# A change to a kernel

A Trainium2 kernel in raw Bass. Each change is traced through the code before it is run; then its result is given, and at the end why.

## The inputs

From the reference program:

~~~python
D_MODEL = 1024
BATCH = 1
SEQ = 256
DEPTH = 2
CHUNK = 64
N_A_LAYERS = DEPTH // 2
N_B_LAYERS = DEPTH - N_A_LAYERS
M_HEADS = 4
M_QK_DIM = D_MODEL // (2 * M_HEADS)
M_V_DIM = D_MODEL // M_HEADS
M_QK_WIDTH = M_HEADS * M_QK_DIM
M_V_WIDTH = M_HEADS * M_V_DIM
M_IN_WIDTH = 2 * M_QK_WIDTH + 2 * M_V_WIDTH + 2 * M_HEADS
GATE_SOFTCAP = 15.0
MH_NORM_EPS = 1e-6
A_HEADS = 16
A_KV_HEADS = 4
A_HEAD_DIM = D_MODEL // A_HEADS
A_GROUP = A_HEADS // A_KV_HEADS
A_KV_WIDTH = A_KV_HEADS * A_HEAD_DIM
WINDOW = 128
WINDOW_CHUNKS = WINDOW // CHUNK
ROPE_THETA = 10000.0
N_EXPERTS = 16
N_GROUPS = 4
EXPERTS_PER_GROUP = N_EXPERTS // N_GROUPS
TOP_K = 2
D_FF_EXPERT = D_MODEL // 2
DN_ALPHA = (2.0 * DEPTH) ** 0.25
DN_BETA = (8.0 * DEPTH) ** -0.25
LN_EPS = 1e-5
kernel_name = 'yoco_mlstm_swa_sink_grouped_moe_deepnorm'
~~~

The reference program's inputs, by name, type and shape:

~~~text
x: float32 [1, 256, 1024]
w_in_a: float32 [1, 1024, 3080]
b_gates_a: float32 [1, 8]
mh_norm_a: float32 [1, 1024]
w_out_a: float32 [1, 1024, 1024]
w_kv_shared: float32 [1024, 512]
w_q_b: float32 [1, 1024, 1024]
sinks_b: float32 [1, 16]
w_out_b: float32 [1, 1024, 1024]
w_router: float32 [1024, 16]
b_router: float32 [16]
w_gu: float32 [2, 16, 1024, 1024]
w_down: float32 [2, 16, 512, 1024]
ln_g: float32 [2, 2, 1024]
ln_b: float32 [2, 2, 1024]
~~~

## The kernel

This version passes the check below. Parts that the changes do not touch are left out, as marked.

~~~python
import concourse.bass as bass
from concourse import mybir
from contextlib import ExitStack
F32 = mybir.dt.float32
I32 = mybir.dt.int32
BF16 = mybir.dt.bfloat16
ACT = mybir.ActivationFunctionType
ALU = mybir.AluOpType
AX_X = mybir.AxisListType.X
SEQ, D = 256, 1024
P = 128
NT = SEQ // P
KC = D // P
HALF = 512
M_HEADS, M_V = 4, 256
# ... lines 16 to 20 left out
EXPERTS, GROUPS, FF = 16, 4, 512
PER_GROUP = EXPERTS // GROUPS
FC = FF // P
SLOTS = 64
BLOCK = 32
GW = 32 + M_HEADS
START = 2
QUADS = EXPERTS // 4
# ... lines 29 to 32 left out
LN_EPS, MH_EPS = 1e-5, 1e-6
LOW = -1.0e30
TAKEN = 2.0e30
RING = 22
U_QK, U_V, U_O, U_WO = 0, 4, 8, 12
U_MOE = [16, 122]
U_KV, U_Q, U_WOB = 112, 114, 118
# ... lines 40 to 43 left out
def build(nc, x, w_in_a, b_gates_a, mh_norm_a, w_out_a, w_kv_shared, w_q_b, sinks_b, w_out_b,
          w_router, b_router, w_gu, w_down, ln_g, ln_b, rope, out):
    ctx = ExitStack()
    with ctx:
        def sb(name, shape, dt=F32):
            return ctx.enter_context(nc.sbuf_tensor(name, shape, dt))
        def sem(name):
            return ctx.enter_context(nc.semaphore(name))
# ... lines 52 to 54 left out
        misc = sb("misc", [P, 8])
        ones, token_no, b_gate, extra_f = misc[:, 0:1], misc[:, 1:2], misc[0:GW, 2:3], misc[:, 4:8]
# ... lines 57 to 63 left out
        hT = sb("hT", [P, KC, SEQ])
        bufA = sb("bufA", [P, 2048])
        bufB = sb("bufB", [P, 2048])
# ... lines 67 to 74 left out
        w_gate = v_shift[:, :, :].rearrange("p t n -> p (t n)")[:, 0:KC * GW].rearrange("p (k n) -> p k n", k=KC)
# ... lines 76 to 80 left out
        tanh_rows = bufC[0:GW, 0:SEQ]
        kdup = bufB[:, 0:1024].rearrange("p (t g d n) -> p t g d n", t=NT, g=A_KV, d=2)
        q_rot = [bufA[:, 0:1024], ring[U_KV % RING][:, 0, :]]
        qT = bufB[:, :].rearrange("p (g c r q) -> p g c r q", g=A_KV, c=SEQ // CHUNK, r=2)
        kT = bufC[:, 0:1024].rearrange("p (g n) -> p g n", g=A_KV)
        v_tok = bufC[:, 1024:1536].rearrange("p (t n) -> p t n", t=NT)
# ... lines 87 to 92 stand in the diff
        pickg = bufC[:, 512:768].rearrange("p (t e s) -> p t e s", t=NT, e=4)
        pick1 = bufC[:, 0:256].rearrange("p (t e s) -> p t e s", t=NT, e=2)
        pickg1 = bufC[:, 512:768].rearrange("p (t e s) -> p t e s", t=NT, e=2)
        ye1 = bufB[:, 0:D]
        xe1 = bufB[:, 1024:2048].rearrange("p (k s) -> p k s", k=KC)
# ... lines 98 to 116 left out
        extra = sb("extra", [P, 2], I32)
        ln = st[:, 0:40].rearrange("p (t n) -> p t n", t=NT)
        count = st[:, 0:64]
        d_free, d_sum, d_step, d_in = [st[:, 64 + 8 * n:72 + 8 * n].rearrange("p (m t) -> p m t", t=NT) for n in range(4)]
        d_old = st[:, 128:160]
        dest = sb("dest", [P, QUADS, NT])
        pb = [ctx.enter_context(nc.psum_tensor(f"pb{n}", [P, HALF], F32)) for n in range(8)]
        ring_in = [sem(f"ring_in{n}") for n in range(RING)]
        freed = sem("freed")
        x_in = [sem(f"x_in{t}") for t in range(NT)]
        gates_w_in, params_in = sem("gates_w_in"), sem("params_in")
        rows_in, rows_part, rows_ready = sem("rows_in"), sem("rows_part"), sem("rows_ready")
        gate_zero = sem("gate_zero")
        consts = sem("consts")
        turned = sem("turned")
        hT_dve, hT_act = sem("hT_dve"), sem("hT_act")
# ... lines 133 to 143 left out
        mix_done = sem("mix_done")
        ln_rows, ln_std_in, ln_std, ln_ready = sem("ln_rows"), sem("ln_std_in"), sem("ln_std"), sem("ln_ready")
        logits, rt_exp_in, rt_exp, chosen, placed, lists = (
            sem("logits"), sem("rt_exp_in"), sem("rt_exp"), sem("chosen"), sem("placed"), sem("lists"))
        pick_ready, pickg_ready = sem("pick_ready"), sem("pickg_ready")
        x_got, x_sb = sem("x_got"), sem("x_sb")
        table_done = sem("table_done")
        silu_done, he_ready = sem("silu_done"), sem("he_ready")
        heT_sb, back_sb = sem("heT_sb"), sem("back_sb")
# ... lines 153 to 162 stand in the diff
        sc_done, mx_ready, e_done, es_done, pn_ready, pT_done, pT_sb, pv_done, outT_sb = (
            sem("sc_done"), sem("mx_ready"), sem("e_done"), sem("es_done"), sem("pn_ready"), sem("pT_done"),
# ... lines 165 to 167 left out
        stored = sem("stored")
        block = ctx.enter_context(nc.Block())
# ... lines 170 to 176 stand in the diff
        def _(sp):
            def free_slot(i):
                if i >= RING:
                    sp.wait_ge(freed, i - RING + 1)
                if i == U_KV + RING:
                    sp.wait_ge(qT_done, 4)
            def load(i0, src):
                v = src.rearrange("(q p j) n -> p q j n", p=P, j=2)
                for q in range(src.shape[0] // 256):
                    buf, got = slot(i0 + q)
                    free_slot(i0 + q)
                    sp.dma_start(buf[:, :, :], v[:, q]).then_inc(got, 16)
            def load_down(i0, src):
                v = src.rearrange("(p q j) n -> p q j n", q=2, j=2)
                for q in range(2):
                    buf, got = slot(i0 + q)
                    free_slot(i0 + q)
                    sp.dma_start(buf[:, :, :], v[:, q]).then_inc(got, 16)
            def load_by_head(i0, src):
                v = src.rearrange("(k p) n -> p k n", p=P)
                for q in range(4):
                    buf, got = slot(i0 + q)
                    free_slot(i0 + q)
                    sp.dma_start(buf[:, :, :], v[:, 2 * q:2 * q + 2, :]).then_inc(got, 16)
            def spill(l):
                s = ov[l]
                sp.wait_ge(lists, l + 1)
                rounds = sp.value_load(extra[0:1, l:l + 1], min_val=0, max_val=3)
                with sp.If(rounds > 0):
                    sp.wait_ge(s["dve"], 1)
                    with sp.Fori(0, rounds) as j:
                        with sp.Fori(0, EXPERTS) as e:
                            n0 = (j * EXPERTS + e) * (KC + FC)
                            for k in range(KC + FC):
                                sp.wait_ge(s["w_used"], n0 + (k + START))
                                kk = k if k < KC else k - KC
                                if k < KC:
                                    src = w_gu[l, bass.ds(e, 1), kk // 2 * 256:(kk // 2 + 1) * 256, :].rearrange(
                                        "a (p j) n -> j (a p) n", j=2)[kk % 2]
# ... lines 216 to 230 stand in the diff
            load(u_gu(0, 0), w_gu[0, ORDER[0]])
            for u in range(EXPERTS):
                if u + 1 < EXPERTS:
                    load(u_gu(0, u + 1), w_gu[0, ORDER[u + 1]])
                load_down(u_dn(0, u), w_down[0, ORDER[u]])
            for q in range(2):
                buf, got = slot(U_KV + q)
                free_slot(U_KV + q)
                sp.dma_start(buf[:, :, :].rearrange("p a (b n) -> p (a b) n", b=2).rearrange("p (a j) n -> p a j n", j=2),
                             w_kv_shared.rearrange("(a p j) n -> p a j n", p=P, j=2)[:, 2 * q:2 * q + 2]).then_inc(got, 16)
# ... lines 241 to 251 left out
            for t in range(NT):
                for c in range(2):
                    sp.wait_ge(ln_ready, 2 * (3 * NT + t) + c + 1)
                    sp.dma_start(out[0, t * P:(t + 1) * P, c * HALF:(c + 1) * HALF],
                                 h[:, t, c * HALF:(c + 1) * HALF]).then_inc(stored, 16)
            sp.wait_ge(stored, 16 * 2 * NT)
        NCONST = 11
        @block.gpsimd
        def _(pool):
            nc.gpsimd.memset(ones[:, :], 1.0).then_inc(consts, 1)
            nc.gpsimd.memset(ident[:, :], 0.0).then_inc(consts, 1)
            pool.wait_ge(consts, 2)
            nc.gpsimd.affine_select(out=ident[:, :], in_=ident[:, :], compare_op=ALU.not_equal, fill=1.0, base=0,
                                    pattern=[[-1, P]], channel_multiplier=1).then_inc(consts, 1)
            nc.gpsimd.affine_select(out=tri[:, :], in_=ones[:, 0:1].to_broadcast([P, P]), compare_op=ALU.is_ge, fill=0.0, base=0,
                                    pattern=[[1, P]], channel_multiplier=-1).then_inc(consts, 1)
            nc.gpsimd.memset(slot_no[:, :, :], -1.0e6).then_inc(consts, 1)
            nc.gpsimd.iota(rank16[:, :], pattern=[[-1, EXPERTS]], base=EXPERTS, channel_multiplier=0,
                           allow_small_or_imprecise_dtypes=True).then_inc(consts, 1)
            pool.wait_ge(consts, 6)
# ... lines 272 to 310 left out
        def _(pe):
            mm = nc.tensor.matmul
            def need(i):
                pe.wait_ge(ring_in[i % RING], landed(i))
            def rows_of(src, t, k):
                return src[:, t, k // 2 * 256:(k // 2 + 1) * 256].rearrange("p (n j) -> p j n", j=2)[:, k % 2]
            def turn(src, n, t, j, bank0):
# ... lines 318 to 321 left out
                last.then_inc(turned, 1)
            def stay_awake(bank, n):
                for _ in range(n):
                    mm(pb[bank][:, :], ident[:, :], ident[:, 0:1].to_broadcast([P, HALF]), start=True, stop=True)
            def turn_h(n, ln_no, t, bank0):
                for j in range(2):
                    pe.wait_ge(ln_ready, 2 * (NT * ln_no + t) + j + 1)
                    turn(h, n, t, j, bank0)
            def wait_hT(n, t):
                pe.wait_ge(hT_act, 3 * n + t + 2)
                if t:
                    pe.wait_ge(hT_dve, n + 1)
            def project(i0, t, c, bank, done, between={}, frees=False):
                for k in range(KC):
# ... lines 336 to 341 left out
                    if frees and k == 0:
                        last.then_inc(freed, 1)
                    if t == 1 and c == 1 and k in (1, 3, 5):
                        last.then_inc(freed, 1)
                last.then_inc(done, 1)
            def bcast_row(bank, row, c):
                return mm(pb[bank][:, :], row_pick[:, row:row + 1].to_broadcast([64 + 9, P]),
                          rows3[:, c * HALF:(c + 1) * HALF], start=True, stop=True)
            def ln_bcast(l, which, g0, b0):
                r = 2 * l + which
                for c in range(2):
# ... lines 353 to 374 stand in the diff
                last = mm(pb[4][0:GW, 0:SEQ], w_gate[:, k, :], hT[:, k, :], start=k == 0, stop=k == KC - 1)
            last.then_inc(gates_done, 1)
            for t, c, bank in ((0, 0, 5), (0, 1, 6), (1, 0, 7), (1, 1, 4)):
                if bank == 4:
                    pe.wait_ge(gates_read, 1)
                project(U_V, t, c, bank, v_done)
            pe.wait_ge(lanes_ready, 1)
            pe.wait_ge(v_sb, 4)
            for n, ln_no in enumerate((3, 5)):
                for t in range(NT):
# ... lines 385 to 387 left out
                    if c == 0:
                        last.then_inc(freed, 1)
# ... lines 390 to 403 left out
            pe.wait_ge(p_ready, M_HEADS)
# ... lines 405 to 443 left out
            def moe(l):
# ... lines 445 to 464 left out
                Q0, E0 = QUADS * l + START, EXPERTS * l + START
                def gather(m, f, bank):
                    half, t = f // 2, f % 2
                    if f == 0:
                        pe.wait_ge(pick_ready, Q0 + (m + 1))
                    if m and f == 1:
                        pe.wait_ge(back_sb, Q0 + m - 1)
                    if m == 0 and f == 3:
                        pe.wait_ge(x_sb, Q0 * 4 + 1 - 3 * START)
                    elif m:
                        pe.wait_ge(x_sb, (Q0 + m) * 4 + 2 * half - 3 * START)
# ... lines 476 to 481 left out
                    last.then_inc(x_got, 1)
                def gate_up(u):
                    m, g = u // 4, u % 4
                    pe.wait_ge(he_ready, E0 + u)
                    for k in range(KC):
# ... lines 487 to 490 left out
                        if g == 0 and k % 4 == 0:
                            pe.wait_ge(x_sb, (Q0 + m) * 4 + (k // 4 + 1) * 2 - 3 * START)
# ... lines 493 to 498 left out
                        if k % 2:
                            last.then_inc(freed, 1)
                def turn_table(m):
                    pe.wait_ge(pickg_ready, Q0 + (m + 1))
                    if m < QUADS - 1:
                        pe.wait_ge(x_sb, (Q0 + m + 1) * 4 + 4 - 3 * START)
                    for t in range(NT):
                        last = nc.tensor.transpose(pb[3][:, t * P:(t + 1) * P],
                                                   pickg[:, t, :, :].rearrange("p e s -> p (e s)"), ident[:, :])
# ... lines 508 to 514 stand in the diff
                        for j in range(2):
                            for c in range(2):
                                last = mm(pb[2][c * 64:(c + 1) * 64, :],
                                          heT[u == EXPERTS - 1][:, (2 * hf + j) * 64:(2 * hf + j + 1) * 64],
# ... lines 519 to 528 stand in the diff
                                     skip_group_check=True)
                            if m == QUADS - 1:
                                ins.then_inc(mix_done, 1)
                stay_awake(3, 1)
                for f, bank in enumerate((1, 3, 2, 1)):
                    gather(0, f, bank)
                gate_up(0)
                for m in range(QUADS):
                    u, more = 4 * m, m + 1 < QUADS
# ... lines 538 to 548 stand in the diff
                        gather(m + 1, 2, 1)
                        gather(m + 1, 3, 3)
                    down(u + 2)
# ... lines 552 to 567 stand in the diff
                with pe.If(rounds > 0):
                    pe.wait_ge(s["dve"], 1)
                    with pe.Fori(0, rounds) as j:
                        with pe.Fori(0, EXPERTS) as e:
                            n = j * EXPERTS + e
# ... lines 573 to 583 left out
                            for k in range(KC):
                                pe.wait_ge(s["w_in"], (n * (KC + FC) + (k + 1)) * 16)
# ... lines 586 to 590 left out
                                last.then_inc(s["w_used"], 1)
# ... lines 592 to 596 left out
                            pe.wait_ge(s["ts"], n + 1)
                            for kk in range(FC):
                                pe.wait_ge(s["w_in"], (n * (KC + FC) + (KC + kk + 1)) * 16)
                                for c in range(2):
                                    last = mm(pb[2][c * 64:(c + 1) * 64, :],
                                              heT[0][:, kk * 64:(kk + 1) * 64],
                                              spill_w[:, c * HALF:(c + 1) * HALF], start=kk == 0, stop=kk == FC - 1)
                                last.then_inc(s["w_used"], 1)
                            pe.wait_ge(s["ys"], n + 1)
# ... lines 606 to 620 stand in the diff
                for k in range(KC):
                    if t == 0 and k % 4 == 0:
                        need(U_KV + k // 4)
                    if t == 0 and k == 4:
                        turn_h(3, 1, 1, 4)
                    kvw = slot(U_KV + k // 4)[0][:, :, :].rearrange("p a (b n) -> p (a b) n", b=2)
                    last = mm(pb[4 + t][:, :], hT[:, k, t * P:(t + 1) * P], kvw[:, k % 4, :], start=k == 0, stop=k == KC - 1)
                    if t == 1 and k == 3:
                        last.then_inc(freed, 1)
# ... lines 630 to 674 left out
            def attend(n0, frees=False):
                pe.wait_ge(pT_sb, n0 + 2)
                for gg in range(2):
                    for ci in range(2):
                        for n in (n0, n0 + 1):
# ... lines 680 to 682 left out
                            g, slot = 2 * jj + gg, 2 * gg + ci
# ... lines 684 to 686 left out
                            if frees and (gg, ci, n) == (0, 0, n0):
                                last.then_inc(freed, 1)
# ... lines 689 to 713 left out
        def _(act):
            A = nc.scalar.activation
            n_ach = [0]
            def link(ins):
                n_ach[0] += 1
                ins.then_inc(ach, 1)
# ... lines 720 to 733 stand in the diff
                    A(hT[:, 4 * j:4 * j + 4, t * P:(t + 1) * P],
                      pb[bank0 + 2 * t + j][:, :].rearrange("p (k n) -> p k n", k=4), ACT.Copy).then_inc(hT_act, 1)
# ... lines 736 to 743 stand in the diff
            for j in range(2):
                act.dma_start(w_rt[:, :, :].rearrange("p (a j) n -> p a j n", j=2)[:, :, j],
                              w_router.rearrange("(a p j) n -> p a j n", p=P, j=2)[:, :, j]).then_inc(params_in, 16)
            act.dma_start(b_rt[:, :], b_router.rearrange("(a n) -> a n", a=1).to_broadcast([P, EXPERTS])).then_inc(params_in, 16)
            for r in range(2):
                act.dma_start(sink[64 * r:64 * r + 64, :].rearrange("p (g a) -> p g a", a=2),
                              sinks_b.rearrange("o (g r a) -> r o g a", r=2, a=2)[r].to_broadcast([64, A_KV, 2])
                              ).then_inc(params_in, 16)
# ... lines 752 to 758 stand in the diff
            act.wait_ge(d2a, 1)
            A(tanh_rows, pb[4][0:GW, 0:SEQ], ACT.Tanh, bias=b_gate[:, 0:1], scale=1.0 / CAP).then_inc(gates_read, 1)
            act.wait_ge(gates_read, 1)
            link(A(lane[2], tanh_rows[32:GW, :], ACT.Exp, scale=-CAP))
            A(lane[2], lane[2], ACT.Ln, bias=ones[0:M_HEADS, 0:1]).then_inc(a2d, 1)
            act.wait_ge(rows_ready, 1)
            for n, bank in enumerate((5, 6, 7, 4)):
                act.wait_ge(v_done, n + 1)
                A(val[:, n // 2, (n % 2) * HALF:(n % 2 + 1) * HALF], pb[bank][:, :], ACT.Copy).then_inc(v_sb, 1)
            act.wait_ge(d2a, 2)
            A(st[:, 8:16], st[:, 8:16], ACT.Exp).then_inc(a2d, 1)
            for hd in range(M_HEADS):
                act.wait_ge(w_arg, 2 * hd + 2)
                A(wts[:, hd, :], wts[:, hd, :], ACT.Exp).then_inc(w_exp, 1)
            def o_gate(n, bank):
                act.wait_ge(o_done, n + 1)
                A(gate_o[:, n // 2, (n % 2) * HALF:(n % 2 + 1) * HALF], pb[bank][:, :], ACT.Sigmoid).then_inc(o_sb, 1)
            act.wait_ge(s_done, M_HEADS)
# ... lines 777 to 787 left out
            A(st[:, 32:40], st[:, 32:40], ACT.Sqrt).then_inc(rms_std, 1)
# ... lines 789 to 801 left out
            def moe(l):
# ... lines 803 to 810 left out
                Q0, E0 = QUADS * l + START, EXPERTS * l + START
                def take_x(m, f, bank=1):
                    half, t = f // 2, f % 2
                    act.wait_ge(x_got, (Q0 + m) * 4 + f + 1 - 3 * START)
                    A(xe[m % 2][:, 4 * half:4 * half + 4, :].rearrange("p k (e t s) -> p k e t s", e=4, t=NT)[:, :, :, t, :],
                      pb[bank][:, :].rearrange("p (k e s) -> p k e s", k=4, e=4), ACT.Copy).then_inc(x_sb, 1)
                def take_y(u):
# ... lines 818 to 840 stand in the diff
                        take_x(m + 1, 2)
                        take_x(m + 1, 3, 3)
                    take_y(u + 2)
# ... lines 844 to 855 stand in the diff
                            n = j * EXPERTS + e
                            for half in range(2):
                                act.wait_ge(s["x"], n * 2 + (half + 1))
                                A(xe1[:, 4 * half:4 * half + 4, :].rearrange("p k s -> p (k s)"), pb[1][:, :], ACT.Copy
# ... lines 860 to 865 stand in the diff
            for t in range(NT):
                take_hT(3, t, 4)
            act.wait_ge(shift_zero, 1)
            for t in range(NT):
                act.wait_ge(kv_done, t + 1)
                A(v_tok[:, t, :], pb[4 + t][:, KV_W:2 * KV_W], ACT.Copy)
                if t == 0:
                    A(v_shift[0:64, 1, :], pb[4][64:128, KV_W:2 * KV_W], ACT.Copy)
                A(v_shift[64:128, t, :], pb[4 + t][0:64, KV_W:2 * KV_W], ACT.Copy).then_inc(v_split, 1)
            for b in range(2):
                act.wait_ge(kT_done, b + 1)
                A(kT[:, 2 * b:2 * b + 2, :].rearrange("p g n -> p (g n)"), pb[4 + b][:, :], ACT.Copy).then_inc(kT_sb, 1)
            def take_qT(t):
                for jj in range(2):
                    act.wait_ge(qT_done, 2 * t + jj + 1)
                    for ci in range(2):
                        A(qT[:, 2 * jj:2 * jj + 2, 2 * t + ci, :, :],
                          pb[6 + jj][:, :].rearrange("p (g r c q) -> p g r c q", g=2, r=2, c=2)[:, :, :, ci, :],
                          ACT.Copy).then_inc(qT_sb, 1)
            def exps(n):
# ... lines 886 to 895 left out
                A(st[:, o + 8:o + 12], st[:, o + 8:o + 12], ACT.Exp).then_inc(e_done, 1)
# ... lines 897 to 907 left out
        def _(dve):
            V = nc.vector
            n_dch = [0]
            def link(ins):
                n_dch[0] += 1
                ins.then_inc(dch, 1)
                dve.wait_ge(dch, n_dch[0])
            def take_hT(n, t, bank0):
                if t == 0:
                    return
                dve.wait_ge(turned, 4 * n + 2 * t + 1)
                V.tensor_copy(hT[:, 0:4, t * P:(t + 1) * P], pb[bank0 + 2 * t][:, :].rearrange("p (k n) -> p k n", k=4)
                              ).then_inc(hT_dve, 1)
            def ln_sum(n, t, src, bank0):
                for c in range(2):
                    dve.wait_ge(mix_done, 4 * n + 2 * t + c + 1)
                    cc = slice(c * HALF, (c + 1) * HALF)
                    link(V.scalar_tensor_tensor(out=src[:, t, cc], in0=h[:, t, cc], scalar=ALPHA,
                                                in1=pb[bank0 + 2 * t + c][:, :], op0=ALU.mult, op1=ALU.add))
                    link(V.bn_stats(ln[:, t, 6 * c:6 * c + 6], src[:, t, cc]))
# ... lines 928 to 934 stand in the diff
                                           in1=pb[g_banks[c]][:, :], op0=ALU.subtract, op1=ALU.mult)
                dve.wait_ge(ln_std, NT * n + t + 1)
                link(V.reciprocal(ln[:, t, 16:17], ln[:, t, 15:16]))
                for c in range(2):
# ... lines 939 to 949 stand in the diff
            link(V.tensor_tensor_scan(out=lane[1], data0=ones[0:M_HEADS, 0:1].to_broadcast([M_HEADS, SEQ]),
                                      data1=lane[2], initial=0.0, op0=ALU.mult, op1=ALU.add))
            link(V.scalar_tensor_tensor(out=lane[3], in0=lane[0], scalar=CAP, in1=lane[1], op0=ALU.mult, op1=ALU.add))
            link(V.tensor_tensor_scan(out=lane[2], data0=lane[3], data1=lane[3], initial=0.0, op0=ALU.max, op1=ALU.max))
            V.tensor_scalar(lane[4], lane[2], -1.0, None, ALU.mult)
            V.tensor_tensor(lane[5], lane[1], lane[2], ALU.subtract).then_inc(lanes_ready, 1)
# ... lines 956 to 960 left out
            dve.wait_ge(m_bcast, M_HEADS)
            for hd in range(M_HEADS):
                mb = pb[5 + hd // 2][:, (hd % 2) * SEQ:(hd % 2 + 1) * SEQ]
                V.tensor_scalar(wts[:, hd, 0:SEQ], mb, st[:, hd:hd + 1], 0.0, ALU.add, ALU.min).then_inc(w_arg, 1)
                V.tensor_scalar(wts[:, hd, SEQ:SEQ + P], mb[:, P:SEQ], st[:, 4 + hd:5 + hd], 0.0, ALU.add, ALU.min
                                ).then_inc(w_arg, 1)
            for hd in range(M_HEADS):
                dve.wait_ge(s_done, hd + 1)
                dve.wait_ge(w_masked, 2 * hd + 2)
                V.tensor_tensor(wts[:, hd, :], wts[:, hd, :], pb[hd][:, 0:SEQ + P], ALU.mult).then_inc(p_ready, 1)
# ... lines 971 to 976 left out
            V.reciprocal(st[:, 16:24], st[:, 40:48]).then_inc(den_inv, 1)
            dve.wait_ge(sq_done, 8)
            V.tensor_scalar(st[:, 32:40], st[:, 24:32], 1.0 / M_V, MH_EPS, ALU.mult, ALU.add).then_inc(rms_in, 1)
            dve.wait_ge(rms_std, 1)
            link(V.reciprocal(st[:, 40:48], st[:, 32:40]))
            V.tensor_tensor(st[:, 40:48], st[:, 40:48], st[:, 16:24], ALU.mult).then_inc(std_ready, 1)
            dve.wait_ge(mh_bcast, 1)
            for t in range(NT):
                for c, bank in ((0, 7), (1, 4)):
                    cc = slice(c * HALF, (c + 1) * HALF)
                    dve.wait_ge(o_sb, 2 * t + c + 1)
                    dve.wait_ge(num_sb, M_HEADS * (t + 1))
# ... lines 989 to 996 left out
            def route(l):
# ... lines 998 to 1015 left out
                gs = r_logit[:, 16:24].rearrange("p (t g) -> p t g", t=NT)
# ... lines 1017 to 1100 left out
            def experts(l):
                Q0, E0 = QUADS * l + START, EXPERTS * l + START
                def times_up(u):
                    dve.wait_ge(silu_done, E0 + (u + 1))
                    V.tensor_tensor(act_g[u % 2], act_g[u % 2], pb[0][:, 256:512], ALU.mult).then_inc(he_ready, 1)
                def take_table(m):
                    dve.wait_ge(table_done, QUADS * l + m + 1)
                    V.tensor_copy(back, pb[3][:, 0:2 * P]).then_inc(back_sb, 1)
                def turn_inner(u):
                    dve.wait_ge(he_ready, E0 + (u + 1))
                    turn_blocks(u % 2, u == EXPERTS - 1).then_inc(heT_sb, 1)
                def take_y(u):
# ... lines 1113 to 1121 stand in the diff
                dve.wait_ge(lists, l + 1)
                rounds = dve.value_load(extra[0:1, l:l + 1], min_val=0, max_val=3)
                times_up(0)
                turn_inner(0)
                for m in range(QUADS):
                    u, more = 4 * m, m + 1 < QUADS
                    if m == 0:
                        dve.wait_ge(pick_ready, Q0 + 1)
                    make_pickg(m).then_inc(pickg_ready, 1)
                    if more:
                        make_perm(m + 1).then_inc(pick_ready, 1)
# ... lines 1133 to 1151 left out
                return rounds
            def make_pick1(e):
                return V.tensor_tensor(pick1, slot_no[:, :, :].rearrange("p t (e s) -> p t e s", e=1).to_broadcast([P, NT, 2, SLOTS]),
                                       pos[:, bass.ds(e, 1), :].rearrange("p e t -> p t e").rearrange("p t (e o) -> p t e o", o=1)
                                       .to_broadcast([P, NT, 2, SLOTS]), ALU.is_equal)
# ... lines 1157 to 1165 stand in the diff
                            n = j * EXPERTS + e
                            dve.wait_ge(s["dve"], n + j + 1)
# ... lines 1168 to 1171 left out
                            V.tensor_tensor(act_g[0], act_g[0], pb[0][:, 256:512], ALU.mult).then_inc(s["he"], 1)
                            dve.wait_ge(s["t"], n + 1)
                            V.tensor_copy(back, pb[3][:, 0:2 * P])
                            dve.wait_ge(s["he"], n + 1)
                            turn_blocks(0, 0).then_inc(s["ts"], 1)
# ... lines 1177 to 1206 stand in the diff
            def rotate(dst1, dst2, src, t, nh):
                c = cs[:, t, 0:32].rearrange("p (o n) -> p o n", o=1).to_broadcast([P, nh, 32])
                s = cs[:, t, 32:64].rearrange("p (o n) -> p o n", o=1).to_broadcast([P, nh, 32])
                x1, x2 = src[:, :, 0:32], src[:, :, 32:64]
                V.tensor_tensor(dst1, x1, c, ALU.mult)
                link(V.tensor_tensor(dst2, x2, c, ALU.mult))
# ... lines 1213 to 1228 left out
            def soft_in(n):
# ... lines 1230 to 1241 left out
                V.tensor_tensor(gc(8), sk, gc(0), ALU.subtract).then_inc(mx_ready, 1)
            def soft_out(n):
# ... lines 1244 to 1246 left out
                V.reciprocal(st[:, o + 16:o + 20], st[:, o:o + 4]).then_inc(inv_ready, 1)
# ... lines 1248 to 1298 left out
~~~

## The check

Each version is built for the chip and then run in the instruction-level simulator with its race detector on. The run must end, and the outputs must be finite and agree with the reference within bounds. A version can fail by a data race, a semaphore race, a deadlock, NaN or inf, wrong values, a read of memory that it has not written, or a refusal by the build. The simulator fills memory that was never written with NaN and refuses most reads of bytes that still belong to an earlier tile. The race detector takes semaphore waits and drains, with what follows from them, as order. Queue order serves between TensorE's matmuls and transposes, except in the row-tile case below; on another engine it does not order a compute instruction's write after an earlier compute instruction's read, whatever the distance. It also counts as data races, when nothing orders them, two engines on one PSUM bank and 32-partition quadrant, reads included; two matmuls from different row tiles of one tiling mode into one bank and quadrant; and two Pool instructions in which different Q7 cores both read or both write the same 16 partitions, the cores being counted from each operand's start partition. A wait on an engine's compute instruction covers its earlier compute instructions. Most reads of SBUF or PSUM bytes last written under another tensor's name are refused, padding included.

## Change 1, to the kernel above

~~~diff
--- before.py
+++ after.py
@@ -87,6 +87,7 @@
         prob = [bufA[:, n * 512:(n + 1) * 512] for n in range(2)]
         probT = [bufA[:, 1024 + n * 512:1024 + (n + 1) * 512] for n in range(2)]
         res = gate_o
+        ln_row = [bufB[:, n * D:(n + 1) * D] for n in range(2)]
         xe = [bufB[:, :].rearrange("p (k s) -> p k s", k=KC), hT]
         ye = [bufA[:, t * D:(t + 1) * D] for t in range(NT)]
         pick = [bufC[:, n * 256:(n + 1) * 256].rearrange("p (t e s) -> p t e s", t=NT, e=4) for n in range(2)]
@@ -153,10 +154,10 @@
         mh_used, num_sb, std_ready, rms_in, rms_std, gated = (
             sem("mh_used"), sem("num_sb"), sem("std_ready"), sem("rms_in"), sem("rms_std"), sem("gated"))
         inv_ready = sem("inv_ready")
-        res_in = sem("res_in")
-        y_sb = sem("y_sb")
+        y_sb = [sem(f"y_sb{t}") for t in range(NT)]
+        rows_done, rows_sb = sem("rows_done"), sem("rows_sb")
         ov = [{n: sem(f"ov{l}_{n}") for n in ("w_in", "w_used", "pick", "x", "xs", "gu", "silu", "he", "t",
-                                               "ts", "y", "ys", "z", "zs", "dve")} for l in range(2)]
+                                               "ts", "y", "ys", "z", "g", "gs", "dve")} for l in range(2)]
         kv_done, v_split, k_rot, q_done, q_rotd, kT_done, kT_sb, qT_done, qT_sb, q_moved = (
             sem("kv_done"), sem("v_split"), sem("k_rot"), sem("q_done"), sem("q_rotd"), sem("kT_done"),
             sem("kT_sb"), sem("qT_done"), sem("qT_sb"), sem("q_moved"))
@@ -170,7 +171,7 @@
         def slot(i):
             return ring[i % RING], ring_in[i % RING]
         def landed(i):
-            return 16 * (i // RING + 1) + (16 if i % RING < U_V else 0)
+            return 16 * (i // RING + 1)
         SCB = [[[0, 1], [4, 5]], [[2, 3], [6, 7]]]
         SC_ORDER = [(t, par, jj) for t in range(NT) for jj in range(2) for par in range(2)]
         @block.sync
@@ -216,15 +217,14 @@
                                 else:
                                     src = w_down[l, bass.ds(e, 1), :, :].rearrange("a (p k) n -> k (a p) n", k=FC)[kk]
                                 sp.dma_start(spill_w, src).then_inc(s["w_in"], 16)
-            for t in range(NT):
-                sp.dma_start(h[:, t, :], x[0, t * P:(t + 1) * P, :]).then_inc(x_in[t], 16)
+            def load_x(j):
+                for t in range(NT):
+                    sp.dma_start(h[:, t, j * HALF:(j + 1) * HALF], x[0, t * P:(t + 1) * P, j * HALF:(j + 1) * HALF]).then_inc(x_in[t], 16)
             w_in = w_in_a[0]
-            for q in range(4):
-                buf, got = slot(U_QK + q)
-                for j in range(2):
-                    sp.dma_start(buf[:, :, :].rearrange("p k (b n) -> p (k b) n", n=256).rearrange("p (a j) n -> p a j n", j=2)[:, :, j],
-                                 w_in[:, q * 256:(q + 1) * 256].rearrange("(a p j) n -> p a j n", p=P, j=2)[:, :, j]
-                                 ).then_inc(got, 16)
+            load_x(0)
+            load(U_QK, w_in[0:256, 0:1024])
+            load_x(1)
+            load(U_QK + 1, w_in[256:1024, 0:1024])
             load(U_V, w_in[:, 1024:2048])
             load(U_O, w_in[:, 2048:3072])
             load(U_WO, w_out_a[0])
@@ -353,22 +353,23 @@
                     bcast_row(g0 + c, r, c)
                     last = bcast_row(b0 + c, 4 + r, c)
                 last.then_inc(ln_rows, 1)
-            for first in (x_got, ov[0]["w_used"], ov[1]["w_used"]):
+            for first in (x_got, ov[0]["w_used"], ov[1]["w_used"], ov[0]["z"], ov[1]["z"]):
                 pe.sem_inc(first, START)
             pe.wait_ge(consts, NCONST)
-            for t in range(NT):
-                pe.wait_ge(x_in[t], 16)
-                for j in range(2):
+            for j in range(2):
+                for t in range(NT):
+                    pe.wait_ge(x_in[t], 16 * (j + 1))
                     turn(h, 0, t, j, 4)
-            wait_hT(0, 1)
-            for g in range(8):
-                if g % 2 == 0:
-                    need(U_QK + g // 2)
-                wqk = slot(U_QK + g // 2)[0][:, :, :].rearrange("p k (b n) -> p (k b) n", n=256)
-                for k in range(KC):
-                    last = mm(pb[g // 2][:, (g % 2) * SEQ:(g % 2 + 1) * SEQ], wqk[:, k, (g % 2) * P:(g % 2 + 1) * P],
-                              hT[:, k, :], start=k == 0, stop=k == KC - 1)
-                if g % 2:
+            for k in range(KC):
+                if k % 2 == 0:
+                    need(U_QK + k // 2)
+                if k % 4 == 0:
+                    pe.wait_ge(hT_act, 1 + k // 2)
+                    pe.wait_ge(hT_dve, 1)
+                for g in range(8):
+                    last = mm(pb[g // 2][:, (g % 2) * SEQ:(g % 2 + 1) * SEQ], slot(U_QK + k // 2)[0][:, k % 2, g * P:(g + 1) * P],
+                              hT[:, k, :], start=k == 0 and g % 2 == 0, stop=k == KC - 1, skip_group_check=True)
+                if k % 2:
                     last.then_inc(freed, 1)
             pe.wait_ge(gates_w_in, 96)
             for k in range(KC):
@@ -508,7 +509,8 @@
                     last.then_inc(table_done, 1)
                 def down(u):
                     pe.wait_ge(heT_sb, E0 + (u + 1))
-                    pe.wait_ge(y_sb, (E0 + u) * 2 - START)
+                    for t in range(NT):
+                        pe.wait_ge(y_sb[t], (E0 + u) * 2 - START)
                     for hf in range(2):
                         w = slot(u_dn(l, u) + hf)[0]
                         need(u_dn(l, u) + hf)
@@ -519,10 +521,15 @@
                                           w[:, j, c * HALF:(c + 1) * HALF],
                                           start=(j, hf) == (0, 0), stop=(j, hf) == (1, 1))
                         last.then_inc(freed, 1)
+                def norm_row(n):
+                    if n:
+                        pe.wait_ge(rows_sb, 4 * l + 2)
+                    bcast_row(1, 4 * n + 2 * l + 1, 0)
+                    bcast_row(3, 4 * n + 2 * l + 1, 1).then_inc(rows_done, 1)
                 def scatter(m):
-                    pe.wait_ge(y_sb, (E0 + 4 * m) * 2 + (8 - START))
                     pe.wait_ge(back_sb, Q0 + (m + 1))
                     for t in range(NT):
+                        pe.wait_ge(y_sb[t], (E0 + 4 * m) * 2 + (8 - START))
                         for c in range(2):
                             ins = mm(pb[4 + 2 * t + c][:, :], back[:, t * P:(t + 1) * P],
                                      ye[t][:, c * HALF:(c + 1) * HALF], start=False, stop=m == QUADS - 1,
@@ -538,11 +545,15 @@
                     gate_up(u + 1)
                     if m:
                         scatter(m - 1)
+                    if not more:
+                        norm_row(0)
                     down(u)
                     gate_up(u + 2)
                     if more:
                         gather(m + 1, 0, 1)
                         gather(m + 1, 1, 3)
+                    else:
+                        norm_row(1)
                     down(u + 1)
                     gate_up(u + 3)
                     if more:
@@ -552,16 +563,11 @@
                     if more:
                         gate_up(u + 4)
                     else:
+                        pe.wait_ge(rows_sb, 4 * (l + 1))
                         turn_table(m)
-                        pe.wait_ge(x_sb, (Q0 + QUADS) * 4 - 3 * START)
-                        bcast_row(1, 2 * l + 1, 0)
                     down(u + 3)
-                bcast_row(0, 2 * l + 1, 1)
-                pe.wait_ge(back_sb, Q0 + QUADS)
-                bcast_row(3, 4 + 2 * l + 1, 0)
                 scatter(QUADS - 1)
                 overflow(l)
-                bcast_row(2, 4 + 2 * l + 1, 1).then_inc(ln_rows, 1)
             def overflow(l):
                 s = ov[l]
                 rounds = pe.value_load(extra[0:1, l:l + 1], min_val=0, max_val=3)
@@ -606,15 +612,16 @@
                             for t in range(NT):
                                 for c in range(2):
                                     last = mm(pb[4 + 2 * t + c][:, :], back[0:SLOTS, t * P:(t + 1) * P],
-                                              ye1[0:SLOTS, c * HALF:(c + 1) * HALF], start=True, stop=True)
+                                              ye1[0:SLOTS, c * HALF:(c + 1) * HALF], start=False, stop=True,
+                                              skip_group_check=True)
                             last.then_inc(s["z"], 1)
-                            pe.wait_ge(s["zs"], n * 4 + (4 + START))
-                    bcast_row(1, 2 * l + 1, 0)
-                    bcast_row(0, 2 * l + 1, 1)
-                    bcast_row(3, 4 + 2 * l + 1, 0)
+                    for n, row in enumerate((2 * l + 1, 4 + 2 * l + 1)):
+                        if n:
+                            pe.wait_ge(s["gs"], 2)
+                        bcast_row(1, row, 0)
+                        bcast_row(3, row, 1).then_inc(s["g"], 1)
             moe(0)
-            pe.wait_ge(res_in, 1)
-            stay_awake(4, 4)
+            stay_awake(1, 4)
             turn_h(3, 1, 0, 4)
             for t in range(NT):
                 wait_hT(3, t)
@@ -720,14 +727,15 @@
                 act.wait_ge(ach, n_ach[0])
             for first in (x_sb, silu_done):
                 act.sem_inc(first, START)
-            act.wait_ge(gate_zero, 2)
-            for g in range(2):
-                w4 = w_in_a[0, :, 3072 + g * M_HEADS:3072 + (g + 1) * M_HEADS]
-                for j in range(2):
-                    act.dma_start(w_gate[:, :, 32 * g:32 * g + M_HEADS].rearrange("p (a j) n -> p a j n", j=2)[:, :, j],
-                                  w4.rearrange("(a p j) n -> p a j n", p=P, j=2)[:, :, j]).then_inc(gates_w_in, 16)
-                act.dma_start(b_gate[32 * g:32 * g + M_HEADS, :],
-                              b_gates_a[0, g * M_HEADS:(g + 1) * M_HEADS].rearrange("(h o) -> h o", o=1)).then_inc(gates_w_in, 16)
+            def gate_weights():
+                act.wait_ge(gate_zero, 2)
+                for g in range(2):
+                    w4 = w_in_a[0, :, 3072 + g * M_HEADS:3072 + (g + 1) * M_HEADS]
+                    for j in range(2):
+                        act.dma_start(w_gate[:, :, 32 * g:32 * g + M_HEADS].rearrange("p (a j) n -> p a j n", j=2)[:, :, j],
+                                      w4.rearrange("(a p j) n -> p a j n", p=P, j=2)[:, :, j]).then_inc(gates_w_in, 16)
+                    act.dma_start(b_gate[32 * g:32 * g + M_HEADS, :],
+                                  b_gates_a[0, g * M_HEADS:(g + 1) * M_HEADS].rearrange("(h o) -> h o", o=1)).then_inc(gates_w_in, 16)
             def take_hT(n, t, bank0):
                 for j in range(t, 2):
                     act.wait_ge(turned, 4 * n + 2 * t + j + 1)
@@ -736,8 +744,13 @@
             def ln_std_part(n, t):
                 act.wait_ge(ln_std_in, NT * n + t + 1)
                 A(ln[:, t, 15:16], ln[:, t, 14:15], ACT.Sqrt).then_inc(ln_std, 1)
-            for t in range(NT):
-                take_hT(0, t, 4)
+            act.wait_ge(consts, 2)
+            A(misc[:, 3:4], ones[:, 0:1], ACT.Copy)
+            for t, j, n in ((0, 0, 1), (0, 1, 3), (1, 1, 4)):
+                act.wait_ge(turned, n)
+                A(hT[:, 4 * j:4 * j + 4, t * P:(t + 1) * P],
+                  pb[4 + 2 * t + j][:, :].rearrange("p (k n) -> p k n", k=4), ACT.Copy).then_inc(hT_act, 1)
+            gate_weights()
             act.dma_start(rows[0][0:4], ln_g.rearrange("l w n -> (l w) n")).then_inc(rows_in, 16)
             act.dma_start(rows[0][4:8], ln_b.rearrange("l w n -> (l w) n")).then_inc(rows_in, 16)
             act.dma_start(rows[0][8:9], mh_norm_a).then_inc(rows_in, 16)
@@ -752,7 +765,7 @@
             for a in range(2):
                 act.dma_start(cs[:, :, a * 32:(a + 1) * 32], rope[a].rearrange("(t p) n -> p t n", p=P)).then_inc(params_in, 16)
             for g in range(8):
-                act.wait_ge(freed, U_QK + g // 2 + 1)
+                act.wait_ge(freed, U_V)
                 A(qkT[:, g, :], pb[g // 2][:, (g % 2) * SEQ:(g % 2 + 1) * SEQ], ACT.Copy,
                   scale=1.0 if g < 4 else float(M_QK) ** -0.5).then_inc(qk_sb, 1)
             act.wait_ge(gates_done, 1)
@@ -818,23 +831,32 @@
                     g = u % 4
                     act.wait_ge(freed, u_dn(l, u) + 2)
                     for t in range(NT):
-                        last = A(ye[t][g * BLOCK:(g + 1) * BLOCK, HALF:2 * HALF],
-                                 pb[2][64 + t * BLOCK:64 + (t + 1) * BLOCK, :], ACT.Copy)
-                    last.then_inc(y_sb, 1)
+                        A(ye[t][g * BLOCK:(g + 1) * BLOCK, HALF:2 * HALF],
+                          pb[2][64 + t * BLOCK:64 + (t + 1) * BLOCK, :], ACT.Copy).then_inc(y_sb[t], 1)
                 def silu(u):
                     act.wait_ge(freed, u_gu(l, u) + 4)
                     A(act_g[u % 2], pb[0][:, 0:256], ACT.Silu).then_inc(silu_done, 1)
                 for f, bank in enumerate((1, 3, 2, 1)):
                     take_x(0, f, bank)
+                def take_row(n):
+                    act.wait_ge(rows_done, 2 * l + n + 1)
+                    for c, bank in ((0, 1), (1, 3)):
+                        A(ln_row[n][:, c * HALF:(c + 1) * HALF], pb[bank][:, :], ACT.Copy).then_inc(rows_sb, 1)
                 silu(0)
+                act.wait_ge(lists, l + 1)
+                rounds = act.value_load(extra[0:1, l:l + 1], min_val=0, max_val=3)
                 for m in range(QUADS):
                     u, more = 4 * m, m + 1 < QUADS
                     silu(u + 1)
+                    if not more:
+                        take_row(0)
                     take_y(u)
                     silu(u + 2)
                     if more:
                         take_x(m + 1, 0)
                         take_x(m + 1, 1, 3)
+                    else:
+                        take_row(1)
                     take_y(u + 1)
                     silu(u + 3)
                     if more:
@@ -844,12 +866,8 @@
                     if more:
                         silu(u + 4)
                     take_y(u + 3)
-                for t in range(NT):
-                    for c in range(2):
-                        act.wait_ge(mix_done, 4 * (2 * l + 1) + 2 * t + c + 1)
-                        A(res[:, t, c * HALF:(c + 1) * HALF], pb[4 + 2 * t + c][:, :], ACT.Copy).then_inc(res_in, 1)
+                A(misc[:, 3:4], ones[:, 0:1], ACT.Sqrt)
                 s = ov[l]
-                rounds = act.value_load(extra[0:1, l:l + 1], min_val=0, max_val=3)
                 with act.If(rounds > 0):
                     with act.Fori(0, rounds) as j:
                         with act.Fori(0, EXPERTS) as e:
@@ -860,6 +878,10 @@
                                   ).then_inc(s["xs"], 1)
                             act.wait_ge(s["w_used"], n * (KC + FC) + (KC + START))
                             A(act_g[0], pb[0][:, 0:256], ACT.Silu).then_inc(s["silu"], 1)
+                    for n in range(2):
+                        act.wait_ge(s["g"], n + 1)
+                        for c, bank in ((0, 1), (1, 3)):
+                            A(ln_row[n][:, c * HALF:(c + 1) * HALF], pb[bank][:, :], ACT.Copy).then_inc(s["gs"], 1)
                 for t in range(NT):
                     ln_std_part(2 * l + 1, t)
             moe(0)
@@ -928,7 +950,7 @@
             def ln_tile(n, t, src, g_banks, b_banks):
                 link(V.bn_aggr(ln[:, t, 12:14], ln[:, t, 0:12]))
                 V.tensor_scalar(ln[:, t, 14:15], ln[:, t, 13:14], LN_EPS, None, ALU.add).then_inc(ln_std_in, 1)
-                dve.wait_ge(ln_rows, n + 1)
+                dve.wait_ge(ln_rows, n // 2 + 1)
                 for c in range(2):
                     cc = slice(c * HALF, (c + 1) * HALF)
                     V.scalar_tensor_tensor(out=src[:, t, cc], in0=src[:, t, cc], scalar=ln[:, t, 12:13],
@@ -939,11 +961,11 @@
                     cc = slice(c * HALF, (c + 1) * HALF)
                     V.scalar_tensor_tensor(out=h[:, t, cc], in0=src[:, t, cc], scalar=ln[:, t, 16:17],
                                            in1=pb[b_banks[c]][:, :], op0=ALU.mult, op1=ALU.add).then_inc(ln_ready, 1)
-            for first in (pick_ready, pickg_ready, he_ready, heT_sb, back_sb, y_sb, ov[0]["zs"], ov[1]["zs"]):
+            for first in (pick_ready, pickg_ready, he_ready, heT_sb, back_sb, y_sb[0], y_sb[1]):
                 dve.sem_inc(first, START)
             V.memset(seek[:, :, :], LOW)
-            for t in range(NT):
-                take_hT(0, t, 4)
+            dve.wait_ge(turned, 2)
+            V.tensor_copy(hT[:, 0:4, P:2 * P], pb[6][:, :].rearrange("p (k n) -> p k n", k=4)).then_inc(hT_dve, 1)
             dve.wait_ge(gates_w_in, 96)
             V.tensor_scalar(b_gate[:, :], b_gate[:, :], 1.0 / CAP, None, ALU.mult).then_inc(d2a, 1)
             dve.wait_ge(a2d, 1)
@@ -1113,9 +1135,8 @@
                     g = u % 4
                     dve.wait_ge(freed, u_dn(l, u) + 2)
                     for t in range(NT):
-                        last = V.tensor_copy(ye[t][g * BLOCK:(g + 1) * BLOCK, 0:HALF],
-                                             pb[2][t * BLOCK:(t + 1) * BLOCK, :])
-                    last.then_inc(y_sb, 1)
+                        V.tensor_copy(ye[t][g * BLOCK:(g + 1) * BLOCK, 0:HALF],
+                                      pb[2][t * BLOCK:(t + 1) * BLOCK, :]).then_inc(y_sb[t], 1)
                 make_pick(0).then_inc(pick_ready, 1)
                 count_rounds(l)
                 make_dest()
@@ -1157,9 +1178,26 @@
             def make_pickg1(e):
                 return V.tensor_tensor(pickg1, pick1, gate[:, bass.ds(e, 1), :].rearrange("p e t -> p t e")
                                        .rearrange("p t (e o) -> p t e o", o=1).to_broadcast([P, NT, 2, SLOTS]), ALU.mult)
+            def moe_norm(n, t):
+                for c in range(2):
+                    dve.wait_ge(mix_done, 4 * n + 2 * t + c + 1)
+                    link(V.bn_stats(ln[:, t, 6 * c:6 * c + 6], pb[4 + 2 * t + c][:, :]))
+                link(V.bn_aggr(ln[:, t, 12:14], ln[:, t, 0:12]))
+                V.tensor_scalar(ln[:, t, 14:15], ln[:, t, 13:14], LN_EPS, None, ALU.add).then_inc(ln_std_in, 1)
+                for c in range(2):
+                    cc = slice(c * HALF, (c + 1) * HALF)
+                    V.scalar_tensor_tensor(out=res[:, t, cc], in0=pb[4 + 2 * t + c][:, :], scalar=ln[:, t, 12:13],
+                                           in1=ln_row[0][:, cc], op0=ALU.subtract, op1=ALU.mult)
+                dve.wait_ge(ln_std, NT * n + t + 1)
+                link(V.reciprocal(ln[:, t, 16:17], ln[:, t, 15:16]))
+                for c in range(2):
+                    cc = slice(c * HALF, (c + 1) * HALF)
+                    V.scalar_tensor_tensor(out=h[:, t, cc], in0=res[:, t, cc], scalar=ln[:, t, 16:17],
+                                           in1=ln_row[1][:, cc], op0=ALU.mult, op1=ALU.add).then_inc(ln_ready, 1)
             def overflow(l, rounds):
                 s = ov[l]
                 with dve.If(rounds > 0):
+                    dve.wait_ge(mix_done, 4 * (2 * l + 1) + 4)
                     with dve.Fori(0, rounds) as j:
                         V.tensor_scalar(pos[:, :, :], pos[:, :, :], float(BLOCK), None, ALU.subtract).then_inc(s["dve"], 1)
                         with dve.Fori(0, EXPERTS) as e:
@@ -1177,30 +1215,17 @@
                             dve.wait_ge(s["w_used"], n * (KC + FC) + (KC + FC + START))
                             V.tensor_copy(ye1[0:64, 0:HALF], pb[2][0:64, :])
                             V.tensor_copy(ye1[0:64, HALF:2 * HALF], pb[2][64:128, :]).then_inc(s["ys"], 1)
-                            dve.wait_ge(s["z"], n + 1)
-                            dve.wait_ge(s["zs"], n * 4 + START)
-                            for t in range(NT):
-                                for c in range(2):
-                                    cc = slice(c * HALF, (c + 1) * HALF)
-                                    V.tensor_tensor(res[:, t, cc], res[:, t, cc], pb[4 + 2 * t + c][:, :], ALU.add
-                                                    ).then_inc(s["zs"], 1)
-                    dve.wait_ge(s["zs"], rounds * (EXPERTS * 4) + START)
-                    for t in range(NT):
-                        for c in range(2):
-                            last = V.bn_stats(ln[:, t, 6 * c:6 * c + 6], res[:, t, c * HALF:(c + 1) * HALF])
-                    last.then_inc(s["dve"], 1)
-                    dve.wait_ge(s["dve"], rounds * (EXPERTS + 1) + 1)
-                    V.tensor_copy(extra_f[:, 3:4], extra_f[:, 1:2])
+                    dve.wait_ge(s["z"], rounds * EXPERTS + START)
+                    V.tensor_copy(extra_f[:, 2:3], extra_f[:, 1:2])
+                    dve.wait_ge(s["gs"], 4)
+                    V.tensor_copy(extra_f[:, 2:3], extra_f[:, 1:2])
             def moe(l):
                 route(l)
                 rounds = experts(l)
-                for t in range(NT):
-                    for c in range(2):
-                        dve.wait_ge(res_in, 4 * l + 2 * t + c + 1)
-                        link(V.bn_stats(ln[:, t, 6 * c:6 * c + 6], res[:, t, c * HALF:(c + 1) * HALF]))
                 overflow(l, rounds)
-                for t in range(NT):
-                    ln_tile(2 * l + 1, t, res, (1, 0), (3, 2))
+                dve.wait_ge(rows_sb, 4 * (l + 1))
+                for t in range(NT):
+                    moe_norm(2 * l + 1, t)
             moe(0)
             for t in range(NT):
                 take_hT(3, t, 4)
~~~

### Trace

1. Hunks in order.
- `ln_row` is a new view of `bufB`.
- `y_sb` becomes one semaphore per t. `rows_done` and `rows_sb` are new. `res_in` goes, and the overflow set swaps `zs` for `g`, `gs`.
- `landed` loses its extra 16 for slots 0-3.
- SP: x arrives in column halves, two DMAs per `x_in[t]`; QK weights arrive by row blocks.
- PE start: turns go j-outer, and QK is k-outer over banks 0-3.
- PE moe: `norm_row` writes banks 1, 3; `scatter` waits per t; overflow accumulates in banks 4-7.
- After `moe(0)`, `stay_awake(1, 4)` replaces bank 4.
- ACT: `gate_weights` is later, new hT copies, `misc[:, 3:4]` writes, qk copies wait `freed` 4, `take_row`, an earlier `value_load`.
- DVE: `ln_rows` index, the hT copy, `y_sb[t]`, `moe_norm`, a new overflow tail.

2. x load. SP runs `load_x(0)`: two DMAs, one on each of `x_in[0]`, `x_in[1]`. Then comes one ring DMA, then `load_x(1)`: one more +16 on each. These slots are first-trip, so `free_slot` waits for nothing. No SP wait stands between the first and second DMA of one `x_in[t]`, and both can be in flight.

3. The reader is `pe.wait_ge(x_in[t], 16 * (j + 1))`. For j=0 it waits for 16 and then transposes `h[:, t, 0:512]`. Can the j=1 DMA help to reach 16? The Trainium skill's DMA page says each engine posts its own +1, that DMAs on a queue are not completion ordered, and that with two in flight on one semaphore the lower wait may pass before the first has landed. For t=0, 15 increments of the first and one of the second already make 16, with part of the first half missing. No line orders the second DMA after the PE's wait. For j=1 the wait is 32, the total, and that one is sound. So the wait for 16 can be met by different increments.

4. Compare the other DMA counts. `gates_w_in` waits for all 96. Ring slots have one DMA per trip, with `freed` between trips. The spill's `w_in` is held by `w_used`, one DMA at a time. The removed QK load put two DMAs on one semaphore but waited for both. Only `x_in[t]` now takes an intermediate value with two in flight.

5. Ring counts. Slots 0-3 now get one DMA of 16 each: `load(U_QK, ...)` q=0, and `load(U_QK + 1, w_in[256:1024...])` q=0..2. `landed(0)=16`; trip two gives 32. The odd-k `freed` gives 4 increments as before, so later numbering holds.

6. QK layout. Buffer row p, j holds channel 256q+2p+j, and `rows_of` takes the same split for hT chunk k. Columns g·128 match the old group. In bank 0, k=0: g=0 has start and clears the bank's bits; g=1 has start False and overwrites its clear columns; k=1..7 accumulate. The PSUM page allows this idiom, with disjoint columns. ACT then waits `freed` 4, after the last k.

7. hT order. `turned` goes (t0,j0)=1, (t1,j0)=2, (t0,j1)=3, (t1,j1)=4. ACT takes banks 4, 5, 7 at 1, 3, 4; DVE takes bank 6 at 2. PE at k=0 needs `hT_act` 1 and `hT_dve` 1, chunks 0-3 of both t. At k=4 it needs `hT_act` 3, the rest. The counts agree; the body of `turn` is left out.

8. `misc[:, 3:4]`: column 3 lies between `b_gate` (2) and `extra_f` (4:8), and `ones` is ready at `consts` 2, both memsets before the pool's own wait. No overlap.

9. `y_sb[t]` starts at 2; ACT and DVE each add 1 per u. `down(0)` waits 2, `down(15)` waits 32, and `scatter(3)` waits 34, all 16 pairs. For layer 1, E0=18 and `down(0)` waits 34. These are exact totals, because the next `take_y` needs a `freed` from the next `down`.

10. `norm_row` in m=3. Is bank 3 still read by DVE's `take_table(2)`? `scatter(2)` just before waits `back_sb` Q0+3. Is bank 1 read by `take_x(3,2)`? `gate_up(12)` waits on `x_sb`. `norm_row(1)` waits `rows_sb` 2 and `turn_table(3)` waits 4. ACT order is silu(13), row 0, take_y(12), silu(14), row 1, take_y(13), the order PE supplies, so no cycle. `ln_row` overwrites `xe[0]`, whose m=2 readers precede `rows_done`; m=3 uses hT.

11. `moe_norm`. `mix_done` comes per bank and t, so without overflow rounds reads follow the final write of that bank. Each VectorE instruction has at most one PSUM input. `res` is read back after the linked reciprocal. `ln_rows` now rises only in `ln_bcast`, so n=0 waits 1 and n=2 waits 2. How the residual gets into banks 4-7 is left out.

12. Overflow. `z` starts at 2, and DVE waits rounds·16+2, after every scatter. PE's second bcast waits `gs` 2. But after the last pair nothing on PE waits for `gs` 4, and `stay_awake(1, 4)` writes bank 1 while ACT may still copy row 1 out of it. That is a bank conflict, in layer 0 only and only if `rounds > 0`; `count_rounds` depends on data not printed. With rounds 0, `rows_sb` 4 has already been waited for.

13. Weighing. The `x_in` wait lies on the first path of every run and needs no data condition: two unordered DMAs share a semaphore that is waited on at the intermediate value 16. The bank 1 conflict comes much later and is conditional. The x data itself could also be read early, but the defect is that of the wait. The forecast is a semaphore race on `x_in`; it would pass only if the detector takes same-queue DMA completions as ordered, and rounds is zero in layer 0.

Verdict before the run: it fails with a semaphore race (chance of passing: 25 in 100).

### Result

The version failed with a semaphore race.

~~~text
SemaphoreRace: PE (I-822) waits for semaphore $123 x_in0 >= 16, which can be met by SP (I-52) (incremented it to 16) and also by SP (I-55) (incremented it to 32): on hardware the wait may pass after either.
~~~

## Trying a fix

Step 3 found this fault. In the message, PE's I-822 is the j=0 wait on `x_in0` for 16. SP's I-52 and I-55 are the two column-half DMAs for t=0, which share that semaphore; `x_in1` has the same slip.

~~~diff
--- before.py
+++ after.py
@@ -125,5 +125,5 @@
         ring_in = [sem(f"ring_in{n}") for n in range(RING)]
         freed = sem("freed")
-        x_in = [sem(f"x_in{t}") for t in range(NT)]
+        x_in = [sem(f"x_in{n}") for n in range(2 * NT)]
         gates_w_in, params_in = sem("gates_w_in"), sem("params_in")
         rows_in, rows_part, rows_ready = sem("rows_in"), sem("rows_part"), sem("rows_ready")
@@ -220,5 +220,5 @@
             def load_x(j):
                 for t in range(NT):
-                    sp.dma_start(h[:, t, j * HALF:(j + 1) * HALF], x[0, t * P:(t + 1) * P, j * HALF:(j + 1) * HALF]).then_inc(x_in[t], 16)
+                    sp.dma_start(h[:, t, j * HALF:(j + 1) * HALF], x[0, t * P:(t + 1) * P, j * HALF:(j + 1) * HALF]).then_inc(x_in[NT * j + t], 16)
             w_in = w_in_a[0]
             load_x(0)
@@ -359,5 +359,5 @@
             for j in range(2):
                 for t in range(NT):
-                    pe.wait_ge(x_in[t], 16 * (j + 1))
+                    pe.wait_ge(x_in[NT * j + t], 16)
                     turn(h, 0, t, j, 4)
             for k in range(KC):
~~~

Indices 0 to 3 give each of the four DMAs its own semaphore, so every wait for 16 is that DMA's full count. Both sides use `NT * j + t`, and the halves still load separately. Two more semaphores are needed, likely within the 256 on the core, of which some are reserved. A second fault may show: the missing PE wait for `gs` 4 before `stay_awake(1, 4)`, if layer 0 has overflow rounds. Left-out uses of `x_in` are a small risk. Chance of passing: 76 in 100.

The patched version passed the check.

The pass confirms that one semaphore per DMA closes the race; the patched version was not run on a chip. It cures the fault and gives up only two more semaphores, keeping the split load. It does not clear the pair in step 12: if layer 0 has overflow rounds, no printed PE wait for `gs` 4 precedes `stay_awake(1, 4)`, which is another place to mend.

## Why change 1 failed

The deciding rule is in the Trainium skill's DMA page: a DMA's increment arrives in single steps from engines that finish independently, so while several DMAs are in flight on one semaphore, only their full count shows that the data of any one of them has landed.

Before the change one DMA per `x_in[t]` made 16 the total. A chip would be harmed too: `turn(h, 0, t, 0, 4)` could transpose bytes of `h[:, t, 0:512]` that have not landed; the page records such stale reads on trn2.

The trace in hindsight. Steps 3 and 4 decided it and hold: step 3 found the intermediate wait, and step 4 rightly set the other DMA counts apart. Step 7 left the body of `turn` open and step 11 the residual's path into banks 4-7; both rested on left-out lines. Step 12's doubt about `stay_awake(1, 4)` writing bank 1 while ACT may copy the second row out of it is not settled. The patched version keeps that pair and passed, but the pair needs `rounds > 0` in layer 0.

To carry over. When one load is split into several DMAs on one semaphore, check every wait below the total. It is sound if each DMA that the wait does not count is ordered after that wait, or after the completion of the DMAs that it does count. Otherwise give each DMA its own semaphore, or wait for the total.
